# A change to a kernel

A Trainium2 kernel in raw Bass. Each change is traced through the code before it is run; then its result is given, and at the end why.

## The inputs

From the reference program:

~~~python
D_MODEL = 1024
BATCH = 1
SEQ = 1024
DEPTH = 1
CTX_LEN = 256
GRID_W = 64
NORM_EPS = 1e-6
ROPE_BASE = 10000.0
Q_BLOCK = 128
GDN_HEADS = 4
GDN_DK = 128
GDN_DV = 128
GDN_CHUNK = 64
CONV_W = 5
GDN_WIDTH = GDN_HEADS * GDN_DV
GDN_QK = GDN_HEADS * GDN_DK
GDN_CONV_CH = 2 * GDN_QK + GDN_WIDTH
GDN_COLS = GDN_CONV_CH + GDN_WIDTH + 4 * GDN_HEADS
MLA_HEADS = 4
MLA_Q_RANK = 256
MLA_KV_RANK = 128
MLA_NOPE = 64
MLA_ROPE = 32
MLA_V = 64
MLA_WIDTH = MLA_HEADS * MLA_V
MLA_COLS = MLA_Q_RANK + MLA_KV_RANK + MLA_ROPE + MLA_WIDTH
MLA_SCALE = (MLA_NOPE + MLA_ROPE) ** -0.5
DIFF_HEADS = 4
DIFF_QK = 32
DIFF_V = 64
DIFF_WIDTH = DIFF_HEADS * DIFF_V
DIFF_QK_COLS = DIFF_HEADS * 2 * DIFF_QK
DIFF_COLS = 2 * DIFF_QK_COLS + 2 * DIFF_WIDTH
DIFF_SCALE = DIFF_QK ** -0.5
MIX_WIDTH = GDN_WIDTH + MLA_WIDTH + DIFF_WIDTH
IN_COLS = GDN_COLS + MLA_COLS + DIFF_COLS
kernel_name = 'hybrid_parallel_groups_dit_block'
_drawn_inputs = setup_inputs
def setup_inputs(seed: int = 0) -> dict:
    key = jax.random.key(seed)
    ks = jax.random.split(key, 20)
    L = DEPTH
    def nrm(k, shape, s):
        return jax.random.normal(k, shape, jnp.float32) * s
    dt = jnp.exp(jax.random.uniform(ks[11], (L, 2, GDN_HEADS), jnp.float32,
                                    minval=math.log(1e-3), maxval=math.log(1e-1)))
    return {
        'x': nrm(ks[0], (BATCH, SEQ, D_MODEL), 1.0),
        'c': nrm(ks[1], (BATCH, D_MODEL), 1.0),
        'ctx': nrm(ks[2], (BATCH, CTX_LEN, D_MODEL), 1.0),
        'c_ctx': nrm(ks[3], (D_MODEL,), 1.0),
        'ada_w': nrm(ks[4], (L, D_MODEL, 3 * D_MODEL), 0.5 * D_MODEL ** -0.5),
        'ada_b': nrm(ks[5], (L, 3 * D_MODEL), 0.01),
        'pre_gain': 1.0 + nrm(ks[6], (L, D_MODEL), 0.02),
        'post_gain': 1.0 + nrm(ks[7], (L, D_MODEL), 0.02),
        'w_in': nrm(ks[8], (L, D_MODEL, IN_COLS), D_MODEL ** -0.5),
        'gdn_conv': nrm(ks[9], (L, CONV_W, GDN_CONV_CH), CONV_W ** -0.5),
        'gdn_a_log': jnp.log(jax.random.uniform(ks[10], (L, 2, GDN_HEADS), jnp.float32, minval=1.0, maxval=16.0)),
        'gdn_dt_bias': dt + jnp.log(-jnp.expm1(-dt)),
        'gdn_out_gain': 1.0 + nrm(ks[12], (L, GDN_DV), 0.02),
        'mla_q_gain': 1.0 + nrm(ks[13], (L, MLA_Q_RANK), 0.02),
        'mla_w_uq': nrm(ks[14], (L, MLA_Q_RANK, MLA_HEADS * (MLA_NOPE + MLA_ROPE)), MLA_Q_RANK ** -0.5),
        'mla_kv_gain': 1.0 + nrm(ks[15], (L, MLA_KV_RANK), 0.02),
        'mla_w_ukv': nrm(ks[16], (L, MLA_KV_RANK, MLA_HEADS * (MLA_NOPE + MLA_V)), MLA_KV_RANK ** -0.5),
        'diff_lambda': nrm(ks[17], (L, 4, DIFF_QK), 0.1),
        'diff_sub_gain': 1.0 + nrm(ks[18], (L, DIFF_V), 0.02),
        'w_out': nrm(ks[19], (L, MIX_WIDTH, D_MODEL), MIX_WIDTH ** -0.5),
    }
def setup_inputs(seed=0):
    import zlib
    import numpy as np
    out = dict(_drawn_inputs(seed))
    spreads = {}
    factors = {'ada_b': 4.635,
     'pre_gain': 6.936,
     'post_gain': 8.0,
     'gdn_out_gain': 8.0,
     'mla_q_gain': 8.0,
     'mla_w_uq': 3.785,
     'mla_kv_gain': 8.0,
     'diff_lambda': 8.0,
     'diff_sub_gain': 8.0}
    for name, (base, spread) in spreads.items():
        noise = np.random.default_rng([zlib.crc32(name.encode()), seed]).standard_normal(out[name].shape)
        drawn = base * np.exp(spread * noise) if base else spread * noise
        out[name] = __import__('jax').numpy.asarray(drawn.astype(out[name].dtype))
    for name, factor in factors.items():
        out[name] = (out[name] * factor).astype(out[name].dtype)
    return out
~~~

## The kernel

This version passes the check below. Parts that the changes do not touch are left out, as marked.

~~~python
import math
from contextlib import ExitStack
import numpy as np
import concourse.bass as bass
from concourse import mybir
F32 = mybir.dt.float32
ALU = mybir.AluOpType
ACT = mybir.ActivationFunctionType
AX = mybir.AxisListType
P = 128
D = 1024
KD = D // P
LAT, CTX = 1024, 256
TOK = LAT + CTX
NT = TOK // P
NLAT = LAT // P
SEG = 512
H = 4
DK = 128
QK_COLS = H * DK
# ... lines 21 to 24 left out
MLA_NOPE, MLA_ROPE, MLA_V = 64, 32, 64
MLA_QK = MLA_NOPE + MLA_ROPE
MLA_SCALE = MLA_QK ** -0.5
Q_RANK, KV_RANK = 256, 128
DIFF_QK, DIFF_V = 32, 64
DIFF_SCALE = DIFF_QK ** -0.5
# ... lines 31 to 37 stand in the diff
GATES_AT = 7
KR0 = 64
LEVELS = [1 << i for i in range(7)]
# ... lines 41 to 49 left out
def segments(n):
    return [(s, min(SEG, n - s)) for s in range(0, n, SEG)]
def hybrid_block(nc, x, ctx_in, cols_d, const_d, rope_d, ada_w, w_in, w_uq, w_ukv, w_out, out):
    es = ExitStack()
    with es:
# ... lines 55 to 58 left out
        def need(eng, s, n):
            if n > 0:
                eng.wait_ge(s, n)
        ps = es.enter_context(nc.psum_tensor("ps", [P, 8, SEG], F32))
        hT_spill = nc.dram_tensor("hT_spill", [P, KD * TOK], F32, kind="Internal").ap()
# ... lines 64 to 67 left out
        ARENA_KB = 184
        arena = sb("arena", [P, ARENA_KB * 256])
        def view(kb, *shape):
            n = int(np.prod(shape))
            lo = int(kb * 256)
            assert lo + n <= ARENA_KB * 256
            v = arena[:, lo:lo + n]
            if len(shape) == 2:
                v = v.rearrange("p (a b) -> p a b", b=shape[1])
            if len(shape) == 3:
                v = v.rearrange("p (a b c) -> p a b c", b=shape[1], c=shape[2])
            return v
        def col(name, i=0, n=1):
            return cols[:, COLS[name][0] + i:COLS[name][0] + i + n]
        def cst(name):
            return const[:, CONSTS.index(name), :]
# ... lines 84 to 87 left out
        ident, ones = cst("ident"), cst("ones")
# ... lines 89 to 100 left out
        eps_col = take(1)
# ... lines 102 to 126 left out
        misc = view(162, TOK)
# ... lines 128 to 132 left out
        xa, na, en, sp, g_, beta, gam, tot, dtk, EG, EKD, GL, bek = [gate(i) for i in range(13)]
# ... lines 134 to 143 left out
        S = view(20, 2, H * P)
        Sg = view(24, 2, H * P)
        R = view(28, 2, H * P)
        Vn = view(32, 2, H * P)
        Vs = view(36, 2, H * P)
# ... lines 149 to 155 stand in the diff
        ckv = view(80, TOK)
        krT = view(85, TOK)
        dq = view(90, 2, LAT)
        dk = view(98, 2, TOK)
        dv_tok = view(108, NT, H * DIFF_V)
# ... lines 161 to 163 left out
        rbuf = view(139, LAT)
        uq_sb = view(143, 2, H * MLA_QK)
        ukv_sb = view(146, H * P)
        rope = view(164, 2, LAT)
        QTm = view(0, H, LAT)
        KTm = view(16, H, TOK)
# ... lines 170 to 177 stand in the diff
        d_sq = view(162, H, 64)
        dqz = [view(36, 2 * H, P), view(85, 2 * H, P)]
# ... lines 180 to 197 left out
        setup c_exp c_one c_rec c_silu ada_mm row_read mod_turn mod_add mod_A gp_done ssq_done rs_done xn_done xT_mm hT_dve hT_act
        diag_done gp_mm GP_done in_mm evac_done conv_step exp_done silu_done sq_done aux_mm aux_read rn_done
# ... lines 200 to 208 stand in the diff
        x_in = [sm[f"x_in{i}"] for i in range(3)]
        ada_in = [sm[f"ada_in{i}"] for i in range(3)]
# ... lines 211 to 216 left out
        NG = len(GDN_TILES)
        GROUPS = [(0, 4), (4, 4), (8, 2)]
        def ntok(kind):
            return LAT if kind in LAT_ONLY else TOK
# ... lines 221 to 236 left out
        def aux_at(i, what):
            return [(j, a) for j, a in enumerate(AUX) if a[4] == i and a[0] in what]
        def head_of(t):
            return (t - 1) % H
        def y_of(t):
            kind = GDN_TILES[t]
# ... lines 243 to 248 stand in the diff
                kind = REST_TILES[j - 1]
                if kind in ("za", "dq", "dk"):
                    for s, w in segments(LAT):
                        AUX2.append((kind, j - 1, s, w, j))
# ... lines 253 to 258 stand in the diff
        CT = [j for j, k in enumerate(REST_TILES) if j not in ZT]
        order = [[8, 9] + list(range(8)), [9, 8] + list(range(7, -1, -1))]
# ... lines 261 to 269 left out
        def _(sp):
# ... lines 271 to 286 left out
            sp.dma_start(hT_spill, arena[:, 0:KD * TOK]).then_inc(sm["spill"], 16)
            sp.wait_ge(sm["evac_done"], 1)
            sp.dma_start(kr_spill, misc[KR0:KR0 + MLA_ROPE, :]).then_inc(sm["spill_kr"], 16)
# ... lines 290 to 302 stand in the diff
            sp.dma_start(ukv_sb, w_ukv).then_inc(sm["uq_in"], 16)
            for i in range(NG + W_RING, len(TILES)):
                sp.wait_ge(sm["in2_mm"], i - W_RING + 1 - NG)
                sp.dma_start(w_ring[:, i % W_RING, :, :], w_in[i]).then_inc(w_in_s[i % W_RING], 16)
            sp.wait_ge(sm["mq_done"], H)
            sp.wait_ge(sm["kr_done"], 1)
            sp.wait_ge(sm["mv_mm"], 5)
            sp.wait_ge(sm["mk_mm"], H)
# ... lines 311 to 328 left out
        def turn_x(pe, gi):
            t0, n = GROUPS[gi]
            for k in range(KD):
# ... lines 332 to 336 left out
                    pe.wait_ge(sm["hT_dve"] if q % 2 == 0 else sm["hT_act"], (q - 4) // 2 + 1)
                for t in range(n):
# ... lines 339 to 358 stand in the diff
                                        cst("swap")[KR0:KR0 + 32, KR0:KR0 + 32],
                                        QTm[KR0:KR0 + 32, h, s:s + w], start=True, stop=True)
            last.then_inc(sm["mq_swap"], 1)
        @block.tensor
        def _(pe):
            mm, tr = nc.tensor.matmul, nc.tensor.transpose
# ... lines 365 to 391 left out
            for i in range(NG + 3):
# ... lines 393 to 413 left out
                for j, (what, t, s, w, _) in aux_at(i, ("gates", "turn", "logits")):
                    wait_aux(pe, j)
                    bank = 6 + j % 2
# ... lines 417 to 486 left out
            for i in range(NT):
# ... lines 488 to 506 left out
                for d in range(2):
                    m = 2 * i + d
                    pe.wait_ge(sm["r_done"], 2 * (m + 1))
                    pe.wait_ge(sm["um_done"], m + 1)
# ... lines 511 to 514 left out
                for d in range(2):
# ... lines 516 to 522 left out
                    if c < NLAT:
                        for h in range(H):
                            last = mm(ps[:, 4 * d, h * P:(h + 1) * P], QK[:, d * NLAT + c, h * P:(h + 1) * P],
                                      Vn[:, d, h * P:(h + 1) * P], start=True, stop=True)
                        last.then_inc(sm["qkv_mm"], 1)
            NR = len(REST_TILES)
# ... lines 529 to 546 stand in the diff
                        h = t - first_of["za"]
# ... lines 548 to 553 stand in the diff
                            for c in range(w // P):
                                last = tr(ps[:, bank, c * P:(c + 1) * P], dvT[:, s + c * P:s + (c + 1) * P], ident)
                        else:
# ... lines 557 to 578 stand in the diff
                b = 2 * (h % 2)
                need(pe, sm["mq_ev"], h - 1)
                for s, w in segments(LAT):
                    for k in range(2):
                        last = mm(ps[0:MLA_QK, b + s // SEG, 0:w], uq_sb[:, k, h * MLA_QK:(h + 1) * MLA_QK],
                                  cq[:, k, s:s + w], start=(k == 0), stop=(k == 1))
                last.then_inc(sm["mq_mm"], 1)
                if h >= 1:
                    swap_q(pe, h - 1)
            for v in range(NT // 2):
                if v < 2:
                    pe.wait_ge(sm["mq_ev"], H)
                else:
                    pe.wait_ge(sm["mv_ev"], v - 1)
                for e in range(2):
                    c = 2 * v + e
                    last = mm(ps[:, v % 2, 256 * e:256 * e + 256], ckv[:, c * P:(c + 1) * P],
                              ukv_sb.rearrange("p (h a) -> p h a", h=H)[:, :, MLA_NOPE:], start=True, stop=True)
                last.then_inc(sm["mv_mm"], 1)
            swap_q(pe, H - 1)
# ... lines 599 to 605 stand in the diff
                    last = mm(ps[0:MLA_NOPE, b + s // SEG, 0:w], ukv_sb[:, h * P:h * P + MLA_NOPE],
                              ckv[:, s:s + w], start=True, stop=True)
                last.then_inc(sm["mk_mm"], 1)
            def scores(n):
                qb, u = UNITS[n]
                qc = slice(qb * P, (qb + 1) * P)
                for e, st in enumerate(sets_of(n)):
                    if st >= 2:
                        pe.wait_ge(sm["p_exp"], st - 1)
                    if st < 2:
                        pe.wait_ge(sm["mk_ev"], H)
                        pe.wait_ge(sm["mk_rope"], H)
                        pe.wait_ge(sm["mq_done"], H)
# ... lines 619 to 630 left out
            def turn_probs(n, gi):
# ... lines 632 to 634 left out
                if gi == 0:
                    if u < H:
                        pe.wait_ge(sm["p_exp"], sets_of(n)[0] + 1)
# ... lines 638 to 644 stand in the diff
                else:
                    pe.wait_ge(sm["wt_ev_a"], 2 * n + gi)
                for c in range(w // P):
# ... lines 648 to 684 left out
            for t in range(NLAT):
                if t == 0:
                    pe.wait_ge(sm["wo_in"], 16 * KD)
# ... lines 688 to 697 left out
        def _(act):
            A = nc.scalar.activation
            act.wait_ge(sm["cols_in"], 16)
            A(cs_e, col("c", 0, 16), ACT.Exp, scale=-1.0).then_inc(sm["c_exp"], 1)
            act.wait_ge(sm["setup"], 1)
            def x_stat(gi):
# ... lines 704 to 710 left out
                A(r, ssq[:, t0:t0 + n], ACT.Ln, scale=1.0 / D, bias=eps_col).then_inc(sm["rs_done"], 1)
# ... lines 712 to 720 left out
            for gi, (t0, n) in enumerate(GROUPS):
# ... lines 722 to 724 left out
                for k in range(1, KD, 2):
# ... lines 726 to 729 left out
                    A(hT[:, k, t0 * P:(t0 + n) * P], ps[:, 4 + q % 4, 0:n * P], ACT.Identity,
                      scale=mA[:, 2 * k + m:2 * k + m + 1], bias=mod[:, 2 * k + m:2 * k + m + 1]
                      ).then_inc(sm["hT_act"], 1)
            def turned_out(i):
                for j, (what, t, s, w, _) in aux_at(i, ("turn", "logits")):
                    act.wait_ge(sm["aux_mm"], j + 1)
                    bank = 6 + j % 2
# ... lines 737 to 741 left out
                    A(dst[:, s // P:(s + w) // P, h * P:(h + 1) * P],
                      ps[:, bank, 0:w].rearrange("p (c n) -> p c n", n=P), ACT.Copy,
                      scale=0.5 if GDN_TILES[t] == "v" else 1.0).then_inc(sm["aux_read"], 1)
# ... lines 745 to 757 left out
            for i in range(NG + 3):
# ... lines 759 to 782 left out
                if 1 <= t < NG:
# ... lines 784 to 786 left out
                    A(ebuf[:, 0:n], cv[t % 2][:, 0:n], ACT.Tanh, scale=0.5).then_inc(sm["exp_done"], 1)
                jobs = aux_at(i, ("ones",))
                for j, (_, t, s, w, _) in jobs:
                    act.wait_ge(sm["aux_mm"], j + 1)
                    big = float(DK) if GDN_TILES[t] == "q" else 1.0
                    A(sqb[t % 2][:, s:s + w], ps[:, 6 + j % 2, 0:w], ACT.Ln, scale=big,
                      bias=eps_q if GDN_TILES[t] == "q" else eps_k).then_inc(sm["aux_read"], 1)
                if jobs:
# ... lines 795 to 797 left out
                    A(sqb[t % 2][:, 0:n], sqb[t % 2][:, 0:n], ACT.Exp, scale=-0.5).then_inc(sm["rn_done"], 1)
                turned_out(i)
            for g, group in enumerate(INVERSES):
                for s, c in enumerate(group):
                    if g == 0:
                        act.wait_ge(sm["gt_d"], 9)
                        act.wait_ge(sm["in_mm"], NG)
# ... lines 805 to 812 left out
                for s, c in enumerate(group):
                    act.wait_ge(sm["ex_done"], 8 * (c + 1))
                    A(iv[s]["E"], iv[s]["E"], ACT.Exp).then_inc(sm["e_done"], 1)
# ... lines 816 to 819 left out
            for m in LATSTEP:
# ... lines 821 to 824 left out
                for h in range(H):
                    op = A(t2[:, d, h * P:(h + 1) * P], ps[:, 4 * d + 3, h * P:(h + 1) * P], ACT.Copy,
                           scale=EG[:, c, 4 * d + h:4 * d + h + 1])
                op.then_inc(sm["t2_done"], 1)
            o_ss, o_rs = o_stat[:, 0:NLAT * H], o_stat[:, NLAT * H:]
            act.wait_ge(sm["ostat_d"], 1)
            A(o_rs, o_ss, ACT.Ln, scale=1.0 / P, bias=eps_col).then_inc(sm["ostat_a"], 1)
            act.wait_ge(sm["ostat_a"], 1)
            A(o_rs, o_rs, ACT.Exp, scale=-0.5).then_inc(sm["ostat_a"], 1)
            for j, kind in enumerate(REST_TILES):
                act.wait_ge(sm["in2_mm"], j + 1)
                b = 3 * (j % 2)
                i = j - first_of[kind]
# ... lines 838 to 843 stand in the diff
                    need(act, sm["aux2_mm"], len([a for a in AUX2 if a[4] <= j]) if i else 0)
                dst = {"cq": lambda: cq[:, i, :], "ckv": lambda: ckv, "dq": lambda: dq[:, i, :],
                       "dk": lambda: dk[:, i, :], "dv": lambda: dvT}[kind]()
                op = A(dst[:, 0:LAT], ps[:, b:b + 2, :], ACT.Copy, scale=DIFF_SCALE if kind == "dq" else 1.0)
# ... lines 848 to 863 stand in the diff
                A(QTm[0:MLA_QK, h, :], ps[0:MLA_QK, b:b + 2, :], ACT.Copy, scale=MLA_SCALE).then_inc(sm["mq_ev"], 1)
            for v in range(NT // 2):
                act.wait_ge(sm["mv_mm"], v + 1)
                A(V_tok[:, 2 * v:2 * v + 2, :], ps[:, v % 2, :].rearrange("p (a b) -> p a b", a=2),
                  ACT.Copy).then_inc(sm["mv_ev"], 1)
            for h in range(H):
                act.wait_ge(sm["mk_mm"], h + 1)
                b = 3 * (h % 2)
                A(KTm[0:MLA_NOPE, h, 0:LAT], ps[0:MLA_NOPE, b:b + 2, :], ACT.Copy)
                A(KTm[0:MLA_NOPE, h, LAT:TOK], ps[0:MLA_NOPE, b + 2, 0:CTX], ACT.Copy).then_inc(sm["mk_ev"], 1)
                if h == 0:
                    act.wait_ge(sm["kr_done"], 1)
                A(KTm[KR0:MLA_QK, h, :], krT[KR0:MLA_QK, :], ACT.Copy).then_inc(sm["mk_rope"], 1)
            def exps(st):
# ... lines 878 to 881 left out
                if st < 4:
                    act.wait_ge(sm["n_done"], 3)
                b = 3 * (st % 2)
                A(prob[:, st % 4, :], ps[:, b:b + 3, :].rearrange("p a b -> p (a b)")[:, 0:TOK], ACT.Exp,
                  bias=nmax[:, st:st + 1], accum_out=lsum[:, st:st + 1]).then_inc(sm["p_exp"], 1)
# ... lines 887 to 892 left out
            def d_stat(qb):
                act.wait_ge(sm["d_red"], qb + 1)
                A(drs[:, 4 * qb:4 * qb + 4], dss[:, 4 * qb:4 * qb + 4], ACT.Ln, scale=1.0 / DIFF_V,
                  bias=eps_col).then_inc(sm["d_ln"], 1)
                act.wait_ge(sm["d_ln"], qb + 1)
                A(drs[:, 4 * qb:4 * qb + 4], drs[:, 4 * qb:4 * qb + 4], ACT.Exp, scale=-0.5).then_inc(sm["d_exp"], 1)
# ... lines 899 to 910 left out
            for t in range(NLAT):
# ... lines 912 to 917 left out
                A(r, yst[:, t:t + 1], ACT.Ln, scale=1.0 / D, bias=eps_col).then_inc(sm["y_ln"], 1)
                act.wait_ge(sm["y_ln"], t + 1)
                A(r, r, ACT.Exp, scale=-0.5).then_inc(sm["y_exp"], 1)
        @block.vector
        def _(dve):
# ... lines 923 to 928 left out
            V.tensor_scalar(cs_e, cs_e, 1.0, None, ALU.add).then_inc(sm["c_one"], 1)
# ... lines 930 to 1041 left out
            for g, group in enumerate(INVERSES):
# ... lines 1043 to 1050 left out
                for s, c in enumerate(group):
# ... lines 1052 to 1058 left out
                    V.tensor_tensor(Qc, iv[s]["At"], heads(cst("sib1")), ALU.mult).then_inc(sm["q_step"], 1)
# ... lines 1060 to 1065 left out
                for lev in range(6):
                    for s, c in enumerate(group):
                        n = inv_index(g, lev, s)
                        dve.wait_ge(sm["x_mm"], n + 1)
                        V.tensor_tensor(iv[s]["X"], ps[:, 2 * s, :].rearrange("p (h n) -> p h n", n=P),
                                        heads(cst(f"sib{LEVELS[lev + 1]}")), ALU.mult).then_inc(sm["xs_done"], 1)
# ... lines 1072 to 1075 left out
                            V.tensor_tensor(iv[s]["P"], iv[s]["P"],
                                            ps[:, 2 * s, :].rearrange("p (h n) -> p h n", n=P),
                                            ALU.subtract).then_inc(sm["upd"], 1)
# ... lines 1079 to 1084 left out
            for i in range(NT):
# ... lines 1086 to 1102 left out
                for d in range(2):
# ... lines 1104 to 1107 left out
                    V.tensor_tensor(S[:, d, :], Sg[:, d, :], ps[:, 4 * d + 2, :], ALU.add).then_inc(sm["s_upd"], 1)
                    if c < NLAT:
# ... lines 1110 to 1112 left out
                        V.tensor_tensor(t2[:, d, :], t2[:, d, :], ps[:, 4 * d, :], ALU.add).then_inc(sm["o1_done"], 1)
            dve.wait_ge(sm["osq_done"], 1)
            V.tensor_reduce(o_stat[:, 0:NLAT * H], o_sq, AX.X, ALU.add).then_inc(sm["ostat_d"], 1)
            dve.wait_ge(sm["ostat_a"], 2)
            oa3 = o_acc.rearrange("p c (h n) -> p (c h) n", n=P)
            V.tensor_tensor(oa3, oa3, o_stat[:, NLAT * H:].unsqueeze(2).broadcast_to([P, NLAT * H, P]),
                            ALU.mult).then_inc(sm["o_ready"], 1)
            lam4 = col("lam", 0, 128).rearrange("p (a b n) -> p a b n", a=2, b=2)
            lp = lam_p[:, :].rearrange("p (a n) -> p a n", a=2)
            V.tensor_tensor(lp, lam4[:, :, 0, :], lam4[:, :, 1, :], ALU.mult).then_inc(sm["lam_d"], 1)
            dve.wait_ge(sm["lam_d"], 1)
            V.tensor_reduce(lamt[:, 0:2], lp, AX.X, ALU.add).then_inc(sm["lam_d"], 1)
# ... lines 1125 to 1149 stand in the diff
                        V.scalar_tensor_tensor(out=mixT[:, h, s:s + w], in0=ps[:, bank, 0:w], scalar=og_half,
                                               in1=zbuf[:, h % 2, s:s + w], op0=ALU.mult,
                                               op1=ALU.mult).then_inc(sm["aux2_read"], 1)
                    elif kind == "dv":
                        i = t - first_of["dv"]
                        V.tensor_copy(dv_tok[:, s // P:(s + w) // P, i * P:(i + 1) * P],
                                      ps[:, bank, 0:w].rearrange("p (c n) -> p c n", n=P)
                                      ).then_inc(sm["aux2_read"], 1)
                    else:
                        dve.wait_ge(sm["rope_in"], 16)
                        r = ROPED.index(t)
                        if s == 0:
# ... lines 1162 to 1183 stand in the diff
                V.tensor_tensor(rbuf[rows, :].rearrange("p (a b) -> p a b", a=2), ps[rows, 6:8, :],
                                rope[rows, 1, :].rearrange("p (a b) -> p a b", a=2), ALU.mult).then_inc(sm["mq_t"], 1)
                V.tensor_tensor(QTm[rows, h, :], QTm[rows, h, :], rope[rows, 0, :], ALU.mult).then_inc(sm["mq_c"], 1)
                dve.wait_ge(sm["mq_t"], h + 1)
                dve.wait_ge(sm["mq_c"], h + 1)
                V.tensor_tensor(QTm[rows, h, :], QTm[rows, h, :], rbuf[rows, :], ALU.add).then_inc(sm["mq_done"], 1)
# ... lines 1190 to 1192 left out
            V.tensor_scalar(lamt[:, 6:7], lamt[:, 5:6], -LAM_INIT, None, ALU.add).then_inc(sm["lam_d"], 1)
# ... lines 1194 to 1205 left out
            def combine(n):
# ... lines 1207 to 1219 left out
                V.scalar_tensor_tensor(out=p0, in0=p1, scalar=coef[:, n:n + 1], in1=p0, op0=ALU.mult,
                                       op1=ALU.add).then_inc(sm["w_done"], 1)
# ... lines 1222 to 1234 left out
            def square(qb):
# ... lines 1236 to 1238 left out
                V.tensor_reduce(dss[:, 4 * qb:4 * qb + 4], d_sq, AX.X, ALU.add).then_inc(sm["d_red"], 1)
# ... lines 1240 to 1283 left out
        def _(pool):
            G = nc.gpsimd
            pool.wait_ge(sm["xT_mm"], 24)
            for r in raw:
                G.memset(r[:, 0:2], 0.0).then_inc(sm["pad_done"], 1)
                G.memset(r[:, LAT + 2:LAT + 6], 0.0).then_inc(sm["pad_done"], 1)
                G.memset(r[:, RAW_W - 2:RAW_W], 0.0).then_inc(sm["pad_done"], 1)
            for i in range(NG + 3):
                t = i - 1
                if 1 <= t < NG:
                    y = y_of(t)
                    if GDN_TILES[t] in "qk":
# ... lines 1296 to 1298 left out
                        G.tensor_tensor(sqb[t % 2][:, 0:n], y[:, 0:n], y[:, 0:n], ALU.mult).then_inc(sm["sq_done"], 1)
                t = i - 2
                if t in QKI:
# ... lines 1302 to 1304 left out
                    G.tensor_tensor(y[:, 0:n], y[:, 0:n], sqb[t % 2][:, 0:n], ALU.mult).then_inc(sm["fin_done"], 1)
            for g, group in enumerate(INVERSES):
                for s, c in enumerate(group):
# ... lines 1308 to 1314 left out
                    G.tensor_tensor(b["At"], b["At"], b["tmp"], ALU.add).then_inc(sm["pool_w"], 1)
                for lev in range(6):
                    for s, c in enumerate(group):
# ... lines 1318 to 1325 left out
                        G.tensor_tensor(b["M"], b["P"], mask, ALU.mult).then_inc(sm["mn_done"], 1)
                        if lev > 0:
                            pool.wait_ge(sm["upd"], 2 * (n - len(group)) + 2)
                        G.tensor_tensor(b["N"], Qc, mask, ALU.mult).then_inc(sm["mn_done"], 1)
            pool.wait_ge(sm["upd"], 2 * 60)
            G.memset(view(20, 4 * 256), 0.0).then_inc(sm["s_init"], 1)
            G.memset(view(148, 16 * 256), 0.0).then_inc(sm["s_init"], 1)
# ... lines 1333 to 1335 left out
            for i in range(NT + 1):
                for d in range(2):
                    m = 2 * i + d
                    if i < NT:
                        c = order[d][i]
                        need(pool, sm["tr4_mm"], m - 1)
                        G.tensor_tensor(h3(Um[:, d, :]), h3(Q_all[:, c, :]), heads(cst("triu" if d == 0 else "tril")),
                                        ALU.mult).then_inc(sm["um_done"], 1)
# ... lines 1344 to 1346 left out
                    if m - 2 in LATSTEP:
# ... lines 1348 to 1350 left out
                        need(pool, sm["oa_done"], li)
                        G.tensor_tensor(o_acc[:, c, :], o_acc[:, c, :], t2[:, d, :], ALU.add
                                        ).then_inc(sm["oa_done"], 1)
            pool.wait_ge(sm["oa_done"], 16)
            pool.wait_ge(sm["tr4_mm"], 20)
# ... lines 1356 to 1361 stand in the diff
                    r = ROPED.index(t)
                    a = max(q for q, e in enumerate(AUX2) if e[1] == t)
                    dst = (dq if kind == "dq" else dk)[:, t - first_of[kind], 0:LAT]
                    pool.wait_ge(sm["aux2_mm"], a + 1)
# ... lines 1366 to 1379 stand in the diff
                if qb == 1:
                    pool.wait_ge(sm["mk_rope"], H)
                if qb >= 2:
                    pool.wait_ge(sm["sc_mm"], 3 * H * (qb - 1))
                for i in range(2):
                    G.tensor_tensor(dqz[qb % 2][:, 4 * i:4 * i + 4, :],
                                    dq[:, i, qb * P:(qb + 1) * P].unsqueeze(1).broadcast_to([P, 4, P]),
# ... lines 1387 to 1393 left out
def constants():
# ... lines 1395 to 1405 left out
    half = MLA_ROPE // 2
# ... lines 1407 to 1410 left out
    rope = np.stack([np.tile(np.concatenate([cos, cos]), (4, 1)), np.tile(np.concatenate([-sin, sin]), (4, 1))],
                    axis=1)
    return const, np.ascontiguousarray(rope, dtype=np.float32)
def column_order():
    gdn = 4 * QK_COLS + 16
    mla = Q_RANK + KV_RANK + MLA_ROPE + H * MLA_V
    a, b = gdn, gdn + mla
    misc = np.full(P, -1)
    misc[0:16] = np.arange(4 * QK_COLS, gdn)
# ... lines 1420 to 1427 stand in the diff
    from concourse.bass_utils import run_bass_kernel_spmd as _run
    f = lambda a: np.asarray(a)
    tiles = lambda v: f(v).reshape(-1, P).T
    spread = lambda v: np.broadcast_to(f(v).reshape(1, -1), (P, f(v).size))
    const, rope = constants()
    conv = f(gdn_conv)[0].T.reshape(3, H, P, CONV_W)[[1, 0, 2]].transpose(2, 0, 1, 3).reshape(P, -1)
    cols = np.concatenate([
        np.stack([tiles(c), tiles(c_ctx)], axis=2).reshape(P, -1), tiles(ada_b[0]), tiles(pre_gain[0]),
        tiles(post_gain[0]), conv, tiles(gdn_out_gain[0]), tiles(mla_q_gain[0]), tiles(mla_kv_gain[0]),
        np.tile(f(diff_sub_gain)[0], 2).reshape(P, 1), spread(gdn_a_log[0]), spread(gdn_dt_bias[0]),
# ... lines 1438 to 1458 left out
~~~

## The check

Each version is built for the chip and then run in the instruction-level simulator with its race detector on. The run must end, and the outputs must be finite and agree with the reference within bounds. A version can fail by a data race, a semaphore race, a deadlock, NaN or inf, wrong values, a read of memory that it has not written, or a refusal by the build. The simulator fills memory that was never written with NaN and refuses most reads of bytes that still belong to an earlier tile.

## Change 1, to the kernel above

~~~diff
--- before.py
+++ after.py
@@ -31,7 +31,7 @@
 LAM_INIT = 0.8 - 0.6 * math.exp(0.0)
 NEG = -1e30
 GDN_TILES = ["misc"] + ["k"] * H + ["q"] * H + ["v"] * H
-REST_TILES = ["za"] * 4 + ["cq"] * 2 + ["ckv"] + ["zb"] * 2 + ["dq"] * 2 + ["dk"] * 2 + ["dv"] * 2 + ["dz"] * 2
+REST_TILES = ["cq"] * 2 + ["ckv"] + ["dq"] * 2 + ["dk"] * 2 + ["dv"] * 2 + ["za"] * 4 + ["zb"] * 2 + ["dz"] * 2
 TILES = GDN_TILES + REST_TILES
 LAT_ONLY = {"q", "za", "cq", "zb", "dq", "dz"}
 W_RING = 3
@@ -149,7 +149,7 @@
         t2 = view(164, 2, H * P)
         Um = view(168, 2, H * P)
         o_acc = view(148, NLAT, H * P)
-        o_sq = view(0, NLAT * H, P)
+        o_sq = view(40, NLAT * H, P)
         o_stat = sb("o_stat", [P, 2 * NLAT * H])
         mixT = view(40, 8, LAT)
         cq = view(72, 2, LAT)
@@ -170,8 +170,9 @@
         V_tok = view(148, NT, H * MLA_V)
         cq_sq = view(118, 2, LAT)
         kv_sq = view(126, TOK)
-        cq_rn = view(131, LAT)
-        kv_rn = view(135, TOK)
+        cq_rn = view(118, LAT)
+        kv_rn = view(126, TOK)
+        kr_buf = view(122, LAT)
         prob = view(118, 4, TOK)
         wT = view(138, 2, TOK)
         o_tok = view(158, 2, 2 * H * 64)
@@ -200,9 +201,9 @@
         fin_done pad_done misc_out spill spill_kr gt_d gt_a
         gbc_done gb_mm pre_mm ex_done e_done pool_w at_done qk_done q_step tr_mm p_done mn_done x_mm xs_done pq_mm upd
         s_init um_done sg_done ks_mm qs_mm r_done tr4_mm vv_done ds_mm qkv_mm s_upd t2_done o1_done oa_done
-        osq_done ostat_d ostat_a o_ready hT_back kr_back in2_mm z_exp z_done c_evac aux2_mm aux2_read
+        osq_done ostat_d ostat_a o_ready hT_back0 hT_back1 kr_back in2_mm z_exp z_done c_evac aux2_mm aux2_read norm_read
         raw_cos rope_t rope_done lam_d lam_a
-        n_sq n_mm n_ln n_exp n_done mq_mm mq_ev mq_swap mq_t mq_c mq_done mk_mm mk_ev mk_rope mv_mm mv_ev kr_mm kr_t kr_c kr_done
+        n_sq n_exp n_done mq_mm mq_ev mq_swap mq_t mq_c mq_done mk_mm mk_ev mk_rope mv_mm mv_ev kr_c kr_done
         qz_done sc_mm mx_done p_exp l_inv w_done wt_mm wt_ev_a wt_ev_d pv_mm pv_ev d_sqd d_red d_ln d_exp d_norm ot_mm mix_b
         wo_in y_mm y_sq y_ln y_exp y_scaled x2_in0 x2_in1 y_out0 y_out1 y_added""".split()
         sm = {n: sem(n) for n in names}
@@ -243,6 +244,7 @@
             return {"q": lambda: qT[:, head_of(t), :], "k": lambda: kT[:, head_of(t), :],
                     "v": lambda: yv[t % 2]}[kind]()
         QKI = [t for t in range(NG) if GDN_TILES[t] in "qk"]
+        NORM_AT = 4
         AUX2 = []
         for j in range(len(REST_TILES) + 1):
             if j >= 1:
@@ -253,6 +255,16 @@
                 if kind == "dv":
                     for s, w in segments(TOK):
                         AUX2.append((kind, j - 1, s, w, j))
+                if j == NORM_AT:
+                    AUX2 += [("sum_q", -1, s, w, j) for s, w in segments(LAT)]
+                    AUX2 += [("sum_kv", -1, s, w, j) for s, w in segments(TOK)]
+                    AUX2 += [("swap_kr", -1, s, w, j) for s, w in segments(LAT)]
+        def by_act(e):
+            return e[0] in ("sum_q", "sum_kv")
+        def wait_read2(eng, a):
+            if a >= 0:
+                mine = [e for e in AUX2[:a + 1] if by_act(e) == by_act(AUX2[a])]
+                eng.wait_ge(sm["norm_read"] if by_act(AUX2[a]) else sm["aux2_read"], len(mine))
         first_of = {k: REST_TILES.index(k) for k in set(REST_TILES)}
         ROPED = [j for j, k in enumerate(REST_TILES) if k in ("dq", "dk")]
         ZT = [j for j, k in enumerate(REST_TILES) if k[0] == "z" or k == "dz"]
@@ -290,13 +302,15 @@
             for i in range(NG, NG + W_RING):
                 sp.wait_ge(sm["in_mm"], min(i - W_RING + 1, NG))
                 sp.dma_start(w_ring[:, i % W_RING, :, :], w_in[i]).then_inc(w_in_s[i % W_RING], 16)
+            half = KD // 2 * TOK
             sp.wait_ge(sm["spill"], 16)
             sp.wait_ge(sm["spill_kr"], 16)
-            sp.wait_ge(sm["ostat_d"], 1)
+            sp.wait_ge(sm["um_done"], 20)
+            sp.dma_start(arena[:, 0:half], hT_spill[:, 0:half]).then_inc(sm["hT_back0"], 16)
             sp.wait_ge(sm["s_upd"], 20)
             sp.wait_ge(sm["o1_done"], 16)
+            sp.dma_start(arena[:, half:2 * half], hT_spill[:, half:2 * half]).then_inc(sm["hT_back1"], 16)
             sp.wait_ge(sm["oa_done"], 16)
-            sp.dma_start(arena[:, 0:KD * TOK], hT_spill).then_inc(sm["hT_back"], 16)
             sp.dma_start(rope, rope_d).then_inc(sm["rope_in"], 16)
             sp.dma_start(krT[KR0:KR0 + MLA_ROPE, :], kr_spill).then_inc(sm["kr_back"], 16)
             sp.dma_start(uq_sb, w_uq).then_inc(sm["uq_in"], 16)
@@ -339,20 +353,23 @@
                     last = nc.tensor.transpose(ps[:, 4 + q % 4, t * P:(t + 1) * P],
                                                xin[:, t0 + t, k * P:(k + 1) * P], ident)
                 last.then_inc(sm["xT_mm"], 1)
-        def project(pe, i, n, free_sem, free_n, done, parity=None):
+        def project(pe, i, n, free_sem, free_n, done, parity=None, late_half=None):
             parity = i % 2 if parity is None else parity
             pe.wait_ge(w_in_s[i % W_RING], 16 * (i // W_RING + 1))
             if free_sem is not None:
                 need(pe, free_sem, free_n)
             for s, w in segments(n):
                 for k in range(KD):
+                    if late_half is not None and s == 0 and k == KD // 2:
+                        pe.wait_ge(late_half, 16)
                     last = nc.tensor.matmul(ps[:, 3 * parity + s // SEG, 0:w], w_ring[:, i % W_RING, k, :],
                                             hT[:, k, s:s + w], start=(k == 0), stop=(k == KD - 1))
             last.then_inc(done, 1)
         def swap_q(pe, h):
             pe.wait_ge(sm["mq_ev"], h + 1)
             if h == 0:
-                pe.wait_ge(sm["kr_t"], 1)
+                wait_read2(pe, len(AUX2) - 1)
+                wait_read2(pe, len(AUX2) - 2)
             need(pe, sm["mq_t"], h)
             for s, w in segments(LAT):
                 last = nc.tensor.matmul(ps[KR0:KR0 + 32, 6 + s // SEG, 0:w],
@@ -529,18 +546,19 @@
             for j in range(NR + 1):
                 if j < NR:
                     if j == 0:
-                        pe.wait_ge(sm["hT_back"], 16)
+                        pe.wait_ge(sm["hT_back0"], 16)
                         pe.wait_ge(sm["o1_done"], 16)
                     if j >= 2:
                         if j - 2 in ZT:
                             pe.wait_ge(sm["z_done"], ZT.index(j - 2) + 1)
                         else:
                             pe.wait_ge(sm["c_evac"], CT.index(j - 2) + 1)
-                    project(pe, NG + j, ntok(REST_TILES[j]), None, 0, sm["in2_mm"], parity=j % 2)
+                    project(pe, NG + j, ntok(REST_TILES[j]), None, 0, sm["in2_mm"], parity=j % 2,
+                            late_half=sm["hT_back1"] if j == 0 else None)
                 for a, (kind, t, s, w, jj) in enumerate(AUX2):
                     if jj != j:
                         continue
-                    need(pe, sm["aux2_read"], a - 1)
+                    wait_read2(pe, a - 2)
                     bank = 6 + a % 2
                     if kind == "za":
                         pe.wait_ge(sm["o_ready"], 1)
@@ -548,6 +566,16 @@
                         for c in range(w // P):
                             cc = s // P + c
                             last = tr(ps[:, bank, c * P:(c + 1) * P], o_acc[:, cc, h * P:(h + 1) * P], ident)
+                    elif kind == "sum_q":
+                        pe.wait_ge(sm["n_sq"], 3)
+                        for k in range(2):
+                            last = mm(ps[:, bank, 0:w], ones, cq_sq[:, k, s:s + w], start=(k == 0), stop=(k == 1))
+                    elif kind == "sum_kv":
+                        last = mm(ps[:, bank, 0:w], ones, kv_sq[:, s:s + w], start=True, stop=True)
+                    elif kind == "swap_kr":
+                        pe.wait_ge(sm["kr_back"], 16)
+                        last = mm(ps[KR0:KR0 + 32, bank, 0:w], cst("swap")[KR0:KR0 + 32, KR0:KR0 + 32],
+                                  krT[KR0:KR0 + 32, s:s + w], start=True, stop=True)
                     else:
                         pe.wait_ge(sm["c_evac"], CT.index(t) + 1)
                         if kind == "dv":
@@ -557,22 +585,7 @@
                             src = (dq if kind == "dq" else dk)[:, t - first_of[kind], :]
                             last = mm(ps[:, bank, 0:w], cst("swap"), src[:, s:s + w], start=True, stop=True)
                     last.then_inc(sm["aux2_mm"], 1)
-            pe.wait_ge(sm["n_sq"], 3)
             pe.wait_ge(sm["z_done"], len(ZT))
-            pe.wait_ge(sm["c_evac"], len(CT))
-            for s, w in segments(LAT):
-                for k in range(2):
-                    mm(ps[:, s // SEG, 0:w], ones, cq_sq[:, k, s:s + w], start=(k == 0), stop=(k == 1))
-            for s, w in segments(TOK):
-                last = mm(ps[:, 2 + s // SEG, 0:w], ones, kv_sq[:, s:s + w], start=True, stop=True)
-            last.then_inc(sm["n_mm"], 1)
-            pe.wait_ge(sm["kr_back"], 16)
-            for s, w in segments(LAT):
-                last = mm(ps[KR0:KR0 + 32, 6 + s // SEG, 0:w], cst("swap")[KR0:KR0 + 32, KR0:KR0 + 32],
-                          krT[KR0:KR0 + 32, s:s + w], start=True, stop=True)
-                if s == 0:
-                    need(pe, sm["aux2_read"], len(AUX2))
-            last.then_inc(sm["kr_mm"], 1)
             pe.wait_ge(sm["n_done"], 3)
             pe.wait_ge(sm["uq_in"], 32)
             for h in range(H):
@@ -599,7 +612,6 @@
             for h in range(H):
                 if h == 0:
                     pe.wait_ge(sm["mv_ev"], NT // 2)
-                    pe.wait_ge(sm["n_ln"], 2)
                 need(pe, sm["mk_ev"], h - 1)
                 b = 3 * (h % 2)
                 for s, w in segments(TOK):
@@ -638,7 +650,7 @@
                     else:
                         pe.wait_ge(sm["w_done"], qb * H + u - H + 1)
                     if n == 0:
-                        pe.wait_ge(sm["kr_t"], 1)
+                        pe.wait_ge(sm["mq_t"], H)
                     need(pe, sm["wt_ev_d"], n)
                     if n % 8 == 3 and n > 8:
                         pe.wait_ge(sm["mix_b"], 2 * (n // 8))
@@ -838,6 +850,9 @@
                 if j in ZT:
                     z = ZT.index(j)
                     need(act, sm["z_done"], z - 1)
+                    if z == 0:
+                        act.wait_ge(sm["n_done"], 3)
+                        act.wait_ge(sm["kr_done"], 1)
                     A(zexp[:, z % 2, :], ps[:, b:b + 2, :], ACT.Tanh, scale=0.5).then_inc(sm["z_exp"], 1)
                     continue
                 if kind == "dv":
@@ -848,16 +863,18 @@
                 if kind not in LAT_ONLY:
                     op = A(dst[:, LAT:TOK], ps[:, b + 2, 0:CTX], ACT.Copy)
                 op.then_inc(sm["c_evac"], 1)
+                if j == NORM_AT:
+                    sums = [(a, e) for a, e in enumerate(AUX2) if by_act(e)]
+                    for a, (what, _, s, w, _) in sums:
+                        act.wait_ge(sm["aux2_mm"], a + 1)
+                        A((cq_rn if what == "sum_q" else kv_rn)[:, s:s + w], ps[:, 6 + a % 2, 0:w], ACT.Ln,
+                          bias=eps_col, scale=1.0 / (Q_RANK if what == "sum_q" else KV_RANK)
+                          ).then_inc(sm["norm_read"], 1)
+                    act.wait_ge(sm["norm_read"], len(sums))
+                    A(cq_rn, cq_rn, ACT.Exp, scale=-0.5).then_inc(sm["n_exp"], 1)
+                    A(kv_rn, kv_rn, ACT.Exp, scale=-0.5).then_inc(sm["n_exp"], 1)
             act.wait_ge(sm["lam_d"], 4)
             A(lamt[:, 0:2], lamt[:, 0:2], ACT.Exp).then_inc(sm["lam_a"], 1)
-            act.wait_ge(sm["n_mm"], 1)
-            A(cq_rn, ps[:, 0:2, :], ACT.Ln, scale=1.0 / Q_RANK, bias=eps_col).then_inc(sm["n_ln"], 1)
-            A(kv_rn[:, 0:LAT], ps[:, 2:4, :], ACT.Ln, scale=1.0 / KV_RANK, bias=eps_col)
-            A(kv_rn[:, LAT:TOK], ps[:, 4, 0:CTX], ACT.Ln, scale=1.0 / KV_RANK,
-              bias=eps_col).then_inc(sm["n_ln"], 1)
-            act.wait_ge(sm["n_ln"], 2)
-            A(cq_rn, cq_rn, ACT.Exp, scale=-0.5).then_inc(sm["n_exp"], 1)
-            A(kv_rn, kv_rn, ACT.Exp, scale=-0.5).then_inc(sm["n_exp"], 1)
             for h in range(H):
                 act.wait_ge(sm["mq_mm"], h + 1)
                 b = 2 * (h % 2)
@@ -1125,25 +1142,44 @@
             V.tensor_scalar(og_half, col("og"), 0.5, None, ALU.mult).then_inc(sm["lam_d"], 1)
             V.tensor_scalar(lamt[:, 4:5], col("sg"), 0.5 * (1.0 - LAM_INIT), None, ALU.mult).then_inc(sm["lam_d"], 1)
             dve.wait_ge(sm["lam_d"], 4)
+            rows = slice(KR0, KR0 + MLA_ROPE)
+            def latent_norms():
+                dve.wait_ge(sm["n_exp"], 2)
+                for k in range(2):
+                    V.scalar_tensor_tensor(out=cq[:, k, :], in0=cq[:, k, :], scalar=col("qg", k), in1=cq_rn,
+                                           op0=ALU.mult, op1=ALU.mult).then_inc(sm["n_done"], 1)
+                V.scalar_tensor_tensor(out=ckv, in0=ckv, scalar=col("kvg"), in1=kv_rn,
+                                       op0=ALU.mult, op1=ALU.mult).then_inc(sm["n_done"], 1)
+                wait_read2(dve, max(a for a, e in enumerate(AUX2) if e[0] == "swap_kr"))
+                V.tensor_tensor(krT[rows, 0:LAT], krT[rows, 0:LAT], rope[rows, 0, :], ALU.mult).then_inc(sm["kr_c"], 1)
+                dve.wait_ge(sm["kr_c"], 1)
+                V.tensor_tensor(krT[rows, 0:LAT], krT[rows, 0:LAT], kr_buf[rows, :], ALU.add).then_inc(sm["kr_done"], 1)
+                dve.wait_ge(sm["n_done"], 3)
             def z_dest(j):
                 kind = REST_TILES[j]
                 i = j - first_of[kind]
                 return {"za": lambda: zbuf[:, i % 2, :], "zb": lambda: mixT[:, 4 + i, :],
                         "dz": lambda: mixT[:, 6 + i, :]}[kind]()
             for j in range(len(REST_TILES) + 1):
+                if j == NORM_AT + 1:
+                    latent_norms()
                 if j < len(REST_TILES) and j in ZT:
                     z = ZT.index(j)
                     b = 3 * (j % 2)
                     dve.wait_ge(sm["z_exp"], z + 1)
-                    need(dve, sm["aux2_read"], len([e for e in AUX2 if e[0] == "za" and e[1] <= j - 2]))
+                    wait_read2(dve, max([a for a, e in enumerate(AUX2) if e[0] == "za" and e[1] <= j - 2] or [-1]))
                     V.scalar_tensor_tensor(out=z_dest(j).rearrange("p (a b) -> p a b", a=2),
                                            in0=zexp[:, z % 2, :].rearrange("p (a b) -> p a b", a=2), scalar=1.0,
                                            in1=ps[:, b:b + 2, :], op0=ALU.add, op1=ALU.mult).then_inc(sm["z_done"], 1)
                 for a, (kind, t, s, w, jj) in enumerate(AUX2):
-                    if jj != j:
+                    if jj != j or by_act((kind,)):
                         continue
                     dve.wait_ge(sm["aux2_mm"], a + 1)
                     bank = 6 + a % 2
+                    if kind == "swap_kr":
+                        V.tensor_tensor(kr_buf[rows, s:s + w], ps[rows, bank, 0:w], rope[rows, 1, s:s + w],
+                                        ALU.mult).then_inc(sm["aux2_read"], 1)
+                        continue
                     if kind == "za":
                         h = t - first_of["za"]
                         dve.wait_ge(sm["z_done"], ZT.index(t) + 1)
@@ -1162,22 +1198,6 @@
                             need(dve, sm["rope_done"], 2 * r)
                         V.tensor_tensor(rbuf[:, s:s + w], ps[:, bank, 0:w], rope[:, 1, s:s + w],
                                         ALU.mult).then_inc(sm["aux2_read"], 1)
-            dve.wait_ge(sm["n_exp"], 2)
-            for k in range(2):
-                V.scalar_tensor_tensor(out=cq[:, k, :], in0=cq[:, k, :], scalar=col("qg", k), in1=cq_rn,
-                                       op0=ALU.mult, op1=ALU.mult).then_inc(sm["n_done"], 1)
-            V.scalar_tensor_tensor(out=ckv, in0=ckv, scalar=col("kvg"), in1=kv_rn,
-                                   op0=ALU.mult, op1=ALU.mult).then_inc(sm["n_done"], 1)
-            rows = slice(KR0, KR0 + MLA_ROPE)
-            dve.wait_ge(sm["n_done"], 3)
-            dve.wait_ge(sm["kr_mm"], 1)
-            dve.wait_ge(sm["rope_done"], 2 * len(ROPED))
-            V.tensor_tensor(rbuf[rows, :].rearrange("p (a b) -> p a b", a=2), ps[rows, 6:8, :],
-                            rope[rows, 1, :].rearrange("p (a b) -> p a b", a=2), ALU.mult).then_inc(sm["kr_t"], 1)
-            V.tensor_tensor(krT[rows, 0:LAT], krT[rows, 0:LAT], rope[rows, 0, :], ALU.mult).then_inc(sm["kr_c"], 1)
-            dve.wait_ge(sm["kr_t"], 1)
-            dve.wait_ge(sm["kr_c"], 1)
-            V.tensor_tensor(krT[rows, 0:LAT], krT[rows, 0:LAT], rbuf[rows, :], ALU.add).then_inc(sm["kr_done"], 1)
             for h in range(H):
                 dve.wait_ge(sm["mq_swap"], h + 1)
                 dve.wait_ge(sm["mq_done"], h) if h else dve.wait_ge(sm["kr_done"], 1)
@@ -1356,6 +1376,11 @@
             oa = view(148, NLAT * H, P)
             G.tensor_tensor(o_sq, oa, oa, ALU.mult).then_inc(sm["osq_done"], 1)
             for j, kind in enumerate(REST_TILES + [""]):
+                if j == 3:
+                    pool.wait_ge(sm["c_evac"], 3)
+                    for k in range(2):
+                        G.tensor_tensor(cq_sq[:, k, :], cq[:, k, :], cq[:, k, :], ALU.mult).then_inc(sm["n_sq"], 1)
+                    G.tensor_tensor(kv_sq, ckv, ckv, ALU.mult).then_inc(sm["n_sq"], 1)
                 if j - 1 in ROPED:
                     t = j - 1
                     kind = REST_TILES[t]
@@ -1366,14 +1391,8 @@
                     pool.wait_ge(sm["rope_in"], 16)
                     G.tensor_tensor(dst, dst, rope[:, 0, :], ALU.mult).then_inc(sm["rope_done"], 1)
                     pool.wait_ge(sm["rope_done"], 2 * r + 1)
-                    pool.wait_ge(sm["aux2_read"], a + 1)
+                    wait_read2(pool, a)
                     G.tensor_tensor(dst, dst, rbuf, ALU.add).then_inc(sm["rope_done"], 1)
-            pool.wait_ge(sm["z_done"], len(ZT))
-            pool.wait_ge(sm["aux2_read"], len(AUX2))
-            pool.wait_ge(sm["c_evac"], len(CT))
-            for k in range(2):
-                G.tensor_tensor(cq_sq[:, k, :], cq[:, k, :], cq[:, k, :], ALU.mult).then_inc(sm["n_sq"], 1)
-            G.tensor_tensor(kv_sq, ckv, ckv, ALU.mult).then_inc(sm["n_sq"], 1)
             for qb in range(NLAT):
                 if qb == 0:
                     pool.wait_ge(sm["rope_done"], 2 * len(ROPED))
@@ -1420,8 +1439,9 @@
     misc[KR0:KR0 + MLA_ROPE] = a + Q_RANK + KV_RANK + np.arange(MLA_ROPE)
     qkv = np.concatenate([QK_COLS + np.arange(QK_COLS), np.arange(QK_COLS), 2 * QK_COLS + np.arange(QK_COLS)])
     za = 3 * QK_COLS + np.arange(QK_COLS)
-    return np.concatenate([misc, qkv, za, a + np.arange(Q_RANK + KV_RANK),
-                           a + Q_RANK + KV_RANK + MLA_ROPE + np.arange(H * MLA_V), b + np.arange(1024)])
+    zb = a + Q_RANK + KV_RANK + MLA_ROPE + np.arange(H * MLA_V)
+    dqkv, dz = b + np.arange(3 * QK_COLS // 2), b + 3 * QK_COLS // 2 + np.arange(H * DIFF_V)
+    return np.concatenate([misc, qkv, a + np.arange(Q_RANK + KV_RANK), dqkv, za, zb, dz])
 def kernel(x, c, ctx, c_ctx, ada_w, ada_b, pre_gain, post_gain, w_in, gdn_conv, gdn_a_log, gdn_dt_bias,
            gdn_out_gain, mla_q_gain, mla_w_uq, mla_kv_gain, mla_w_ukv, diff_lambda, diff_sub_gain, w_out):
     import concourse.bacc as _bacc
~~~

### Trace

1. The diff in order, no judgement.
   - REST_TILES reordered: cq 0-1, ckv 2, dq 3-4, dk 5-6, dv 7-8, za 9-12, zb 13-14, dz 15-16.
   - `o_sq` moves from KiB 0 to KiB 40.
   - `cq_rn` 118, `kv_rn` 126, new `kr_buf` 122.
   - Semaphores: `hT_back0`, `hT_back1`, `norm_read` added; `hT_back`, `n_mm`, `n_ln`, `kr_mm`, `kr_t` removed.
   - AUX2 gains sum_q, sum_kv and swap_kr at j=4; `by_act` and `wait_read2` are new.
   - SP reloads hT in two halves.
   - PE: `late_half`, new aux kinds, tail block removed, waits in `swap_q` and `turn_probs` changed.
   - ACT: norm logs and exps inside j=4, waits at z=0.
   - DVE: `latent_norms` at j=5, swap_kr read; tail block removed with its waits.
   - Pool: squares at j=3, tail waits removed.
   - Host: `column_order` rearranged.

2. Host order. `dqkv` is b+0..767, dz is b+768..1023, za 512, zb 256. The concatenation is cq/ckv 384, dqkv 768, za 512, zb 256, dz 256 = 2176 = 17 tiles of 128, matching REST_TILES tile by tile.

3. AUX2 by hand. j=4: a0,a1 dq; a2,a3 sum_q; a4,a5,a6 sum_kv; a7,a8 swap_kr. j=5: a9,a10. j=6: a11,a12. j=7: a13,a14. dv: a15-a20. za: a21-a28. Total 29. Banks are 6 + a%2. a4 waits for a2: `norm_read` 1. a8 waits for a6: `norm_read` 5. a9 waits for a7: `aux2_read` 3 (a0, a1, a7). a28 waits for a26. Each semaphore has one incrementing engine that walks its entries in order, so counts name the right reader, and no bank is rewritten before it is read.

4. Does j=4 deadlock? ACT evacuates tile 4, then waits `aux2_mm` 3..7. PE a0 needs `c_evac` 4, which ACT already gave; a2 needs DVE's read of a0; the sums need `n_sq` 3 from Pool, which needs only `c_evac` 3. a7 needs `norm_read` 4. DVE skips ACT's entries and meets a7 with `aux2_mm` 8. Every wait has an earlier producer.

5. Half reload. `half` = 4*1280 floats = 20 KiB, so KiB 0-20 is written after `um_done` 20, the last Pool read of `Q_all`. The definition of `Q_all` and other users of KiB 0-20 are in left-out lines. The second half, KiB 20-40 (S, Sg, R, Vn, Vs), waits `s_upd` 20 and `o1_done` 16; the last o1 add consumes the last qkv product. PE waits `hT_back1` at s=0, k=4, before hT[:,4]. The printed lines are consistent.

6. `o_sq` at KiB 40-56 overlaps mixT 0-3. Its Pool write follows `oa_done` 16 and `tr4_mm` 20. mixT is written by DVE after its own reduce of `o_sq`, with `ostat_a` 2 in between, itself fed by `ostat_d`. Closed.

7. In-place norms. `cq_rn` covers cq_sq[:,0]. ACT writes columns 0:512 after `aux2_mm` 3; PE a3 reads only 512:1024. `kv_rn` over `kv_sq` is likewise disjoint per segment. `kr_buf` (122-126) is cq_sq[:,1], written after `aux2_mm` 8, when both sum_q products are complete. All new operands are fp32; Pool touches SBUF only.

8. Could a later dvT, zexp or zbuf overwrite these scratch bytes too early? Their addresses are left out. z=0 waits `n_done` 3 and `kr_done` 1. For dv at j=7, ACT needs `in2_mm` 8; PE before that issued a11, which waited for the read of a9, which DVE issues after `latent_norms`. Ordered either way.

9. `latent_norms`: cq and ckv are scaled after `n_exp` 2, and the squares that read them precede through `n_sq` and PE. krT is rewritten after DVE's own `aux2_read` 4, so PE's swap reads are over. `n_done` 3 and `kr_done` 1 are reached.

10. PE tail. Banks 0-3 for mq: `z_done` 8 covers tiles 15 and 16, and `c_evac` 9 was met at j=10. Banks 6 and 7: the two `wait_read2` calls in `swap_q` cover a28 and a27.

11. The waits lost with DVE's removed block: `n_exp`, `n_done`, `kr_mm`, and `dve.wait_ge(sm["rope_done"], 2 * len(ROPED))`. That last one stood before a write of `rbuf[rows, :]`. The kr write now goes to `kr_buf`, but the mq loop still writes `rbuf[rows, :]` with `.then_inc(sm["mq_t"], 1)`. What orders it after Pool's last read of rbuf?

12. Pool's reads: `G.tensor_tensor(dst, dst, rbuf, ALU.add)` for r=0..3, raising `rope_done` to 2, 4, 6, 8. DVE's only remaining wait there is `need(dve, sm["rope_done"], 2 * r)`, for r=3 the value 6. Nothing on DVE waits for 8 before the mq loop. The Pool add for tile 6 is the one left open.

13. Look for an indirect path. DVE at mq h=0 waits `mq_swap` 1 and `kr_done` 1. `kr_done` is DVE's own, raised at j=5, before tile 6's swap. `mq_swap` 1 needs PE with `mq_ev` 1, `aux2_read`, `z_done` 8, `n_done` 3, `uq_in` 32. `mq_ev` is ACT after `mq_mm`. `aux2_read`, `z_done` and `n_done` come from DVE; `z_exp` comes from ACT, whose waits are `in2_mm`, `z_done`, `aux2_mm`, `n_done`, `kr_done`, `norm_read`, `lam_d`. The SP weight loads wait `in2_mm`. Of Pool's increments, PE takes `n_sq` 3, now issued at Pool j=3, before any rope add. In the earlier code `n_sq` came after all rope adds. `qz_done` serves the scores, which follow mq.

14. Overlap: rbuf is KiB 139-143, Pool reads all 128 partitions, DVE writes partitions 64-95. Same bytes, two engines, no semaphore chain. The Trainium skill (Architecture) says engines run in parallel and synchronise only through semaphores. That several projections lie between is time, not order.

15. `turn_probs` with `mq_t` H: wT (138-148) overlaps rbuf, but the scores wait `mq_done` H earlier on PE. Closed.

16. Weighing. Tiles, banks, counts and in-place norms hold; no cycle or wrong value appears. The fault is Pool's final rope read of `rbuf` against DVE's first mq write, unordered on every schedule. A race detector that follows semaphores should report it, although the values would probably be right. The forecast is a data race.

Verdict before the run: it fails with a data race (chance of passing: 10 in 100).

### Result

The version failed with a data race.

~~~text
RaceCondition: Single-core race (core 0)
WRITE(arena) without proper synchronization with prior op READ(arena) which is PE instruction #1972, but this WRITE is only synchronized with PE instructions through #1964.
Prior Instruction I-2672 :  PE Matmult out=[dt.float32@ps_set:[[4096, 128], [1, 512]]] in=[dt.float32@arena_set+8960:[[47104, 128], [1, 512]], dt.float32@arena_set+44928:[[47104, 128], [1, 128]]] start_tensor_calc=False stop_tensor_calc=True tile_size=(128, 128) tile_position=(0, 0) 
Current Instruction I-9247 :  PL TensorTensor wait:S[rope_done]>=8 out=[dt.float32@arena_set+9216:[[47104, 128], [1, 512]]] in=[dt.float32@arena_set+23040:[[47104, 128], [0, 4], [1, 128]], dt.float32@cols_set+265:[[269, 128], [1, 4], [0, 128]]] op=AluOpType.mult  update:S[qz_done]++1
Prior Instruction Traceback:
  File 
~~~

## Trying a fix

The PE matmul reads arena+8960 = 7*1280, so hT[:,7,0:512]; the Pool write at arena+9216 = 36*256 is `dqz[0]`, KiB 36-40, overlapping that block. Pool waits only `rope_done` 8. That chain reaches a14, the swap for tile 6 at j=7, likely PE #1964; the eighth matmul after it closes segment 0 of project j=8, matching #1972. Projections j=8 to 16 still read hT. The change removed Pool's `z_done` wait, which covered them; the reorder put them after the last rope. Pool needs every projection finished: `in2_mm` at `len(REST_TILES)` counts exactly those reads. The traceback is cut. The same lost-wait slip stands in the trace's steps 11-14: DVE's first mq write of `rbuf` needs `rope_done` 8, so it is restored there too.

~~~diff
--- before.py
+++ after.py
@@ -1200,4 +1200,6 @@
                                         ALU.mult).then_inc(sm["aux2_read"], 1)
             for h in range(H):
+                if h == 0:
+                    dve.wait_ge(sm["rope_done"], 2 * len(ROPED))
                 dve.wait_ge(sm["mq_swap"], h + 1)
                 dve.wait_ge(sm["mq_done"], h) if h else dve.wait_ge(sm["kr_done"], 1)
@@ -1397,4 +1399,5 @@
                 if qb == 0:
                     pool.wait_ge(sm["rope_done"], 2 * len(ROPED))
+                    pool.wait_ge(sm["in2_mm"], len(REST_TILES))
                 if qb == 1:
                     pool.wait_ge(sm["mk_rope"], H)
~~~

`in2_mm` ends at 17, raised by each projection's last matmul, so Pool's first `dqz[0]` write follows every hT read. No projection needs `qz_done`, and Pool's rope adds precede its new wait, so neither wait closes a cycle. The DVE wait orders tile 6's `rbuf` read before the mq write. The remaining risk is an overlap in left-out addresses, or another order lost with the removed tail waits; the printed views show none, so a pass is likely. Chance of passing: 84 in 100.

The patched version passed the check.

The run confirms that the reported pair is ordered and that no later fault showed; the patched version was not run on a chip. The patch cures the fault. It gives up only Pool's early `dqz[0]` product beside the projections, and keeps the reorder and the early norms. The DVE wait for `rope_done` 8 was not tested alone, so it is not proven. That #1964 is a14 stays a reading that fits the printed counts. The words "the reorder put them after the last rope" hold only for the `za` and `zb` projections, j=9 to 14; the second `dv` and both `dz` projections already stood after the last rope swap on PE before the change, and there Pool's `z_done` wait covered them.

## Why change 1 failed

The rule is from the Trainium skill (Architecture): nothing but a semaphore orders two engines. Before the change `dz` was projected last, so Pool's `z_done` 8 meant that every projection had finished. The same rule decides the `rbuf` pair, which DVE's own `rope_done` 8 used to order. A chip could be harmed: Pool can overwrite hT with q products while tiles 8 to 16 are still being projected, giving wrong projections.

The trace in hindsight. The forecast was right by another cause. Step 12 decided it: `rbuf` between Pool's tile 6 add and DVE's first mq write. The printed lines support that race, and the patched version adds a DVE wait for it; no run shows it alone. The reported pair was missed: step 1 noted "Pool: squares at j=3, tail waits removed", but no step listed what those waits guarded.

Step 11 is false in "The waits lost with DVE's removed block: `n_exp`, `n_done`". Both moved into `latent_norms`; the waits gone are `kr_mm`, `kr_t` and `rope_done`.

Step 13 is true in "`qz_done` serves the scores, which follow mq", but it stopped at the semaphore: the Pool write that raises it was not held behind the projections. Step 16 is false where it names one fault, "The fault is Pool's final rope read of `rbuf`": the reported pair is a second one.

Step 5 rested on left-out lines.

To carry over. When a block is moved earlier on an engine, list each wait deleted with it and check every later instruction on that engine that relied on it: here Pool's `dqz` write into the hT bytes relied on waits that stood before the squares.
